# A change to a kernel

A Trainium2 kernel in raw Bass. Each change is traced through the code before it is run; then its result is given, and at the end why.

## The inputs

From the reference program:

~~~python
D_MODEL = 1024
BATCH = 1
SEQ = 512
DEPTH = 1
DEC_BATCH = 8
DEC_SEQ = 4
PAST_LEN = 256
PAGE_SIZE = 128
HEAD_DIM = 64
H_A = 4
DSA_PAIRS = ((128, 1), (512, 4), (2048, 16))
H_B_GROUP = 2
H_B = H_B_GROUP * len(DSA_PAIRS)
H_C = 6
W_A = H_A * HEAD_DIM
W_B = H_B * HEAD_DIM
W_C = H_C * HEAD_DIM
N_BRANCH = 3
MLSTM_CHUNK = 64
FORGET_BIAS = 3.0
MOBA_BLOCK = 256
MOBA_TOPK = 3
MOBA_QCHUNK = 64
REL_BUCKETS = 32
REL_MAX_DIST = 2048
D_FF = ((8 * D_MODEL + 3 * 256 - 1) // (3 * 256)) * 256
SPLIT_SIZES = (W_A, W_A, W_A, W_A, H_A, H_A, W_B, W_B, W_B, W_C, W_C, W_C, N_BRANCH * D_MODEL)
N_IN = sum(SPLIT_SIZES)
SPLIT_IDX = [int(i) for i in np.cumsum(SPLIT_SIZES)[:-1]]
EPS = 1e-6
kernel_name = 'hybrid_mlstm_dilated_moba_decoder_step'
~~~

The reference program's inputs, by name, type and shape:

~~~text
x_prompt: float32 [1, 512, 1024]
x_sample: float32 [8, 4, 1024]
state_mlstm_C: float32 [1, 8, 4, 64, 64]
state_mlstm_n: float32 [1, 8, 4, 64]
state_mlstm_m: float32 [1, 8, 4]
cache_dsa_kv1: float32 [1, 8, 128, 2, 2, 64]
cache_dsa_kv2: float32 [1, 8, 256, 2, 2, 64]
cache_dsa_kv3: float32 [1, 8, 256, 2, 2, 64]
cache_moba_k: float32 [1, 20, 128, 6, 64]
cache_moba_v: float32 [1, 20, 128, 6, 64]
page_table: int32 [8, 2]
norm_mix: float32 [1, 1024]
w_in: float32 [1, 1024, 6408]
b_if: float32 [1, 8]
mlstm_gain: float32 [1, 256]
rel_bias: float32 [32, 12]
w_br_a: float32 [1, 256, 1024]
w_br_b: float32 [1, 384, 1024]
w_br_c: float32 [1, 384, 1024]
w_out: float32 [1, 1024, 1024]
norm_ffn: float32 [1, 1024]
w_gate_up: float32 [1, 1024, 5632]
w_down: float32 [1, 2816, 1024]
norm_final: float32 [1024]
~~~

## The kernel

This version passes the check below. Parts that the changes do not touch are left out, as marked.

~~~python
from contextlib import ExitStack
import numpy as np
import concourse.bass as bass
from concourse import mybir
ALU = mybir.AluOpType
ACT = mybir.ActivationFunctionType
AXX = mybir.AxisListType.X
F32 = mybir.dt.float32
F32R = mybir.dt.float32r
P = 128
D = 1024
KD = D // P
TP, NB, TB = 512, 8, 4
TS = NB * TB
T = TP + TS
HALF = (256, T - 256)
NT = TP // P
# ... lines 18 to 25 left out
EPS = 1e-6
# ... lines 27 to 53 left out
C_ID, C_CM, C_SM, C_BM, C_NM = 0, 128, 256, 288, 296
# ... lines 55 to 79 left out
class Steps:
    def __init__(self, eng, sem):
        self.eng, self.sem, self.n = eng, sem, 0
    def do(self, ins):
        ins.then_inc(self.sem, 1)
        self.n += 1
        return self.n
    def sync(self):
        self.eng.wait_ge(self.sem, self.n)
    def then(self, ins):
        self.do(ins)
        self.sync()
class Side:
    END = 1e9
    def __init__(self, *programs):
        self.programs = [[next(p, self.END), p] for p in programs]
    def until(self, time):
        while True:
            first = min(self.programs, key=lambda p: p[0])
            if first[0] > time:
                return
            first[0] = next(first[1], self.END)
def build(nc, I, O, X):
    with ExitStack() as ctx:
# ... lines 104 to 108 left out
        def sem(name):
            if name not in sems:
                sems[name] = ctx.enter_context(nc.semaphore(name))
            return sems[name]
        class Map:
            def __init__(self, at, size=None):
                self.at = at
                self.end = top - 64 if size is None else at + size
            def __call__(self, name, shape, dt=F32):
                n = 4 * int(np.prod(shape[1:]))
                assert self.at + n <= self.end, (name, self.at, n, self.end)
                t = nc.alloc_sbuf_tensor_at(name, shape, dt, offset=self.at)
                self.at += n + (-n % 64)
                return t
        keep = Map(low)
        con = keep("con", [P, C_W])
        ident = con[:, C_ID:C_ID + P]
        rowc = keep("rowc", [HA, R_W])
        vecs = keep("vecs", [P, 26])
        ones = keep("ones", [P, P])
        rtok = keep("rtok", [P, 16])
        eps = keep("eps", [P, 1])
# ... lines 131 to 133 left out
        ssq = keep("ssq", [P, T])
        xT = keep("xT", [P, KD, T])
# ... lines 136 to 142 left out
        sq = keep("sq", [P, 2, T])
        region = keep.at
# ... lines 145 to 246 left out
        TH = T // 2
        h8_hi = Map(h_at)("h8_hi", [P, KD // 2, 8, TH], F32R)
        m = Map(region)
        s4_hi = m("s4_hi", [P, 4, 4, TH], F32R)
        h8_lo = m("h8_lo", [P, KD // 2, 8, TH], F32R)
        sv = m("sv", [P, 8, TH])
        wsum = m("wsum", [P, 2, 2, 512])
        wx_hi, wx_lo = (m(n, [P, 2, 512], F32R) for n in ("wx_hi", "wx_lo"))
        u2p5 = m("u2p5", [P, 2, TH])
        s4_lo = m("s4_lo", [P, 4, 4, TH], F32R)
# ... lines 257 to 264 stand in the diff
        w_in, w_gu, w_dn, w_out = I["w_in"][0], I["w_gate_up"][0], I["w_down"][0], I["w_out"][0]
        def rows(w, k0, k1, c0, n):
# ... lines 267 to 269 left out
        def add_load(parts, kts):
            loads.append((parts, 2 * P))
# ... lines 272 to 304 left out
        for c in range(len(KPS)):
            for m_ in range(KPS[c]):
# ... lines 307 to 309 left out
                gate_or_up("up", c, FIRST[c] + m_)
        pairs += [("down", len(KPS) - 1, j) for j in range(KD // 2)]
        NPAIR = len(pairs)
# ... lines 313 to 317 left out
                loads.append(([(0, 0, rows(w_gu, 0, KD, (D_FF if kind == "up" else 0) + 2 * j * P, 256))], 2 * P))
        def depth(n):
# ... lines 320 to 325 stand in the diff
            if n in seven:
                stream += [(n, 1, 0, d)] + held + [(n, p, 0, d) for p in ((6, 5, 7, 2) if held else (5, 6, 2, 7))]
# ... lines 328 to 334 stand in the diff
        opening = {}
        for i, it in enumerate(stream):
            opening.setdefault(it[:2], i)
# ... lines 338 to 354 left out
        def tm(i):
            return n_wout + 0.25 * i
# ... lines 357 to 360 left out
        for n, (parts, _) in enumerate(loads):
# ... lines 362 to 366 left out
        holder, before = {}, {}
# ... lines 368 to 387 left out
            mm_at.append(mm_at[-1] + len(g))
        mm_done, acc_ev, w_hi_done, w_lo_done = sem("mm_done"), sem("acc_ev"), sem("w_hi_done"), sem("w_lo_done")
# ... lines 390 to 396 stand in the diff
        for i, (n, p, k0, k1) in enumerate(stream):
            if n in seven and p in DONE:
                results_at.append((i, i + 1, n, DONE[p]))
            elif n not in seven and p[1] == 1 and k1 == depth(n):
                name = f"{p[0] + 1}{p[2]}"
                results_at.append((i, i + (3.5 if pairs[n][0] != "down" and p[0] == 0 else 1), n, name))
        assert [r[1] for r in results_at] == sorted(r[1] for r in results_at)
        evacs = {(n, name): i + 1 for i, (_, _, n, name) in enumerate(results_at)}
        evac_time = {(n, name): t for _, t, n, name in results_at}
# ... lines 406 to 411 left out
        seeds = {(n, what): i + 1 for i, (_, n, what) in enumerate(copies)}
        halves = {n: i + 1 for i, n in enumerate(sorted(seven))}
# ... lines 414 to 421 stand in the diff
            if n >= 2:
                if n - 2 in seven and name == "b":
                    eng.wait_ge(seeded, max(seeds[n - 2, "u2"], seeds[n - 2, "c"]))
                else:
                    what = {"a": "11", "b": "12", "c": "21", "e": "12" if n - 2 in seven else "22"}[name]
                    eng.wait_ge(ffn_ev, evacs[n - 2, what])
        def bank(n, name):
            return acc[:, BANK[n % 2][name], 0:TH]
# ... lines 430 to 464 left out
        N_TOK = {1: slice(TH, T), 2: slice(0, TH)}
# ... lines 466 to 480 left out
        def load_weights(sp, n):
            parts, ncol = loads[n]
# ... lines 483 to 490 left out
        def split_hi(act, w):
# ... lines 492 to 496 left out
            nc.scalar.activation(split_block(w_hi, w)[:, :, 0:c], raw_block(w)[:, :, 0:c], ACT.Copy).then_inc(w_hi_done, 1)
# ... lines 498 to 506 left out
        def products(pe, side, w, x_hi, x_lo, kx=0, part=None, late=False):
# ... lines 508 to 558 left out
        def store_tok(pool, t):
            pool.wait_ge(sem("tok_done"), 2 * t + 2)
            prompt, sample = token_place(t)
# ... lines 562 to 564 left out
            if name[1] == "b":
# ... lines 566 to 571 left out
                pool.dma_start(dst, sample).then_inc(done, 16)
            else:
# ... lines 574 to 577 left out
                pool.dma_start(dst, sample).then_inc(done, 16)
# ... lines 579 to 586 left out
        for u, (i, heads) in enumerate(units):
            off, mine = 0, []
# ... lines 589 to 652 left out
        with nc.Block() as blk:
            @blk.sync
            def _(sp):
# ... lines 656 to 702 left out
                side = Side(beside())
# ... lines 704 to 726 left out
                for i in range(NT + 1):
                    sp.wait_ge(sem("y_left"), i + 1)
                    sp.wait_ge(sem("y_right"), i + 1)
                    if i < NT:
                        sp.dma_start(o_yp[0, P * i:P * (i + 1), :], o_st[:, i, :]).then_inc(sem("y_stored"), 16)
                    else:
                        sp.dma_start(o_ys.rearrange("b t d -> (b t) d"), o_st[0:TS, i, :]).then_inc(sem("y_stored"), 16)
# ... lines 734 to 736 left out
            def _(pool):
# ... lines 738 to 836 left out
                for k in range(KD):
# ... lines 838 to 842 left out
                    else:
                        pool.wait_ge(sem("gated"), 3 * k + 2)
                        nc.gpsimd.tensor_tensor(mt[:, 0, :], mt[:, 0, :], gated_part(k, 1), ALU.add).then_inc(sem("mg_part"), 1)
# ... lines 846 to 852 left out
            def _(pe):
                def rstd_rows():
                    yield 1.3
                    pe.wait_ge(sem("pool_set"), SET["ssx"])
                    pe.wait_ge(sem("xt_dve"), 6)
                    pe.wait_ge(sem("xt_act"), 2)
                    for i in range(NT + 1):
                        n = P if i < NT else TS
                        pe.wait_ge(sem("diag_done"), i + 1)
                        out = acc[:, 6, P * i:P * i + n] if i < NT else acc[:, 7, 64:64 + TS]
                        nc.tensor.matmul(out, ones[0:n, :], diag[0:n, i, 0:n], start=True, stop=True).then_inc(sem("rstd_mm"), 1)
                def bias_rows():
                    yield 2.1
                    pe.wait_ge(sem("oh_in"), 48)
                    pe.wait_ge(sem("rstd_done"), 2)
                    nc.tensor.matmul(acc[0:HEADS, 4, 0:512], rb[:, :], oh[:, 0:512], start=True, stop=True)
                    nc.tensor.matmul(acc[0:HEADS, 5, 0:REV - 512], rb[:, :], oh[:, 512:REV],
                                     start=True, stop=True).then_inc(sem("tab_mm"), 1)
                def turn():
                    for t, w in enumerate(turns):
                        yield w + 1 + 5 / 16
                        pe.wait_ge(acc_ev, sum_at[w] + 2)
                        if t >= 1:
                            pe.wait_ge(sem("tok_done"), 2 * t)
                        src = turned_from(t)
                        for i in range(NT):
                            ins = nc.tensor.transpose(acc[:, 2, P * i:P * (i + 1)], src[:, P * i:P * (i + 1)], ident)
                        ins.then_inc(sem("tok_tr"), 1)
                        yield w + 1 + 11 / 16
                        pe.wait_ge(sem("tok_done"), 2 * t + 1)
                        nc.tensor.transpose(acc[0:TS, 2, 0:P], src[:, TP:T], ident).then_inc(sem("tok_tr"), 1)
                def mlstm():
# ... lines 885 to 893 left out
                    nc.tensor.transpose(acc[0:TS, 3, 44:48], tails[:, TS:2 * TS], ident[0:HA, 0:HA]).then_inc(sem("bytok_tr"), 1)
# ... lines 895 to 977 left out
                def dilated():
# ... lines 979 to 1024 left out
                    nc.tensor.transpose(acc[0:32, 6, 0:P], stat[:, :, :, :, :].rearrange("p s k j i -> p (s k j i)"),
                                        ident).then_inc(sem("st_tr"), 1)
# ... lines 1027 to 1059 left out
                def attention():
                    for u in range(NU + 3):
                        if u < NU:
                            yield unit_time(u, 0)
                            scores(unit_segs[u][0])
                        if 3 <= u:
                            yield unit_time(u, 0.25)
                            outputs(unit_segs[u - 3][0])
                        if 2 <= u < NU + 2:
                            yield unit_time(u, 0.75)
                            turn_p(unit_segs[u - 2][0])
                def sample():
# ... lines 1072 to 1108 left out
                def second_norm():
                    yield tm(4)
                    pe.wait_ge(sem("ssq_done"), KD)
                    for half in range(2):
                        ins = nc.tensor.matmul(acc[:, OLD[4 + half], 0:HALF[half]], ones[:, :], two(ssq, half), start=True, stop=True)
                    for i in range(NT + 1):
                        n = P if i < NT else TS
                        ins = nc.tensor.matmul(acc[0:n, OLD[4], 300 + i:301 + i], ssq[:, P * i:P * i + n], ones[:, 0:1], start=True, stop=True,
                                               skip_group_check=True)
                    ins.then_inc(sem("ssq_mm"), 1)
                def product(i):
# ... lines 1120 to 1125 left out
                    if n in seven:
# ... lines 1127 to 1130 left out
                        if p == 4:
                            pe.wait_ge(ffn_ev, evacs[n, "22"])
# ... lines 1133 to 1146 left out
                def sample_outputs():
# ... lines 1148 to 1158 left out
                    for j, (q, c) in enumerate(pv):
                        tiles, done, count = ring_tiles("v", q)
                        for b in range(NB):
# ... lines 1162 to 1166 left out
                            ins = nc.tensor.matmul(out4(q), Ppad[:, j % 2, b, :], tiles[:, NC4[q] * b + c, :],
                                                   start=b == 0 and j in (0, 4), stop=False, skip_group_check=True)
                        ins.then_inc(sem("pv_mm"), 1)
                    pe.wait_ge(sem("ptn_ev"), 1)
                    for q in range(6):
                        half, g = divmod(q, 3)
                        ins = nc.tensor.matmul(out4(q)[0:HD], PTn[:, g, HD * half:HD * (half + 1)], vn[:, P * q:P * (q + 1)],
                                               start=False, stop=q in (3, 5), skip_group_check=True)
                    ins.then_inc(sem("pv_mm"), 1)
                    yield T_SA + T_P + 0.1 + len(pv) * D_PV
                    pe.wait_ge(sem("ob_ev"), 2)
# ... lines 1178 to 1183 stand in the diff
                        ins = nc.tensor.transpose(x_bank(k, i // 2)[:, P * (i % 2):P * (i % 2 + 1)],
                                                  x_tok[:, i, P * k:P * (k + 1)], ident)
                        if i % 2 and k % 2:
# ... lines 1187 to 1190 left out
                nc.tensor.transpose(acc[:, 7, 0:26], vrow[:, :], ident[0:26, 0:26]).then_inc(sem("v_tr"), 1)
# ... lines 1192 to 1194 left out
                for k in range(KD):
                    ins = nc.tensor.transpose(acc[:, 7, TS * k:TS * (k + 1)], x_tok[0:TS, NT, P * k:P * (k + 1)],
                                              ident[0:TS, 0:TS])
                ins.then_inc(sem("xs_tr"), 1)
                x_turned(2, range(KD - 2))
# ... lines 1200 to 1206 stand in the diff
                        if half:
                            pe.wait_ge(sem("xs_lo"), 2)
                    pe.wait_ge(sem("h_lo_done"), KD * half + k + 1)
# ... lines 1210 to 1220 left out
                for w in range(n_all):
# ... lines 1222 to 1224 left out
                    elif n_merge <= w < n_wout:
                        products(pe, side, w, mg_hi, mg_lo, part=tile_split(w), late=w == n_merge)
                    else:
                        products(pe, side, w, h_hi, h_lo, part=tile_split(w))
                pe.wait_ge(b_lo, 2 * KD + 1)
                for i, (n, p, k0, k1) in enumerate(stream):
                    side.until(tm(i))
                    if i == 0:
                        pe.wait_ge(acc_ev, n_sum - 4)
                    if i == opening[1, EIGHT_P[0]]:
# ... lines 1235 to 1271 stand in the diff
                def rstd_rows():
                    yield 0.1
                    act.wait_ge(sem("h_lo_done"), KD + 4)
                    for b in (4, 5):
                        nc.scalar.copy(*x_pair(b)).then_inc(sem("xt_act"), 1)
                    squares(3), squares(NT)
                    nc.scalar.activation(ssx[:, :], ssx[:, :], ACT.Sqrt, bias=eps[:, :], scale=1.0 / D).then_inc(sem("std_done"), 1)
                    yield 1.3
                    act.wait_ge(sem("rstd_mm"), NT + 1)
                    nc.scalar.copy(rstd[:, 0:TP], acc[:, 6, :]).then_inc(sem("rstd_done"), 1)
                    nc.scalar.copy(rstd[:, TP:T], acc[:, 7, 64:64 + TS]).then_inc(sem("rstd_done"), 1)
                def turn():
# ... lines 1284 to 1305 left out
                def mlstm():
# ... lines 1307 to 1309 left out
                    nc.scalar.activation(rB[:, :], rB[:, :], ACT.Ln, bias=one[0:HA, :]).then_inc(sem("ln_done"), 1)
# ... lines 1311 to 1318 left out
                    nc.scalar.activation(e_m[0:TS, 16:20], by_tok[0:TS, 36:40], ACT.Exp, scale=-1.0).then_inc(sem("bytok_done"), 1)
# ... lines 1320 to 1322 left out
                    for u in range(HA * NT):
# ... lines 1324 to 1334 left out
                        bias = by_tok[:, HA * i + h:HA * i + h + 1]
# ... lines 1336 to 1338 left out
                        nc.scalar.activation(Wb[:, 0:P], Wb[:, 0:P], ACT.Exp, bias=bias).then_inc(sem("w_done"), 1)
                    yield T_MS + 0.4
                    act.wait_ge(sem("sw_arg"), 1)
                    for h in range(HA):
                        ins = nc.scalar.activation(W[0:TS, 1, TS * h:TS * (h + 1)], W[0:TS, 1, TS * h:TS * (h + 1)], ACT.Exp,
                                                   bias=by_tok[0:TS, 32 + h:33 + h])
# ... lines 1345 to 1350 left out
                    nc.scalar.activation(rs[:, :], rs[:, :], ACT.Sqrt, bias=eps[:, :], scale=1.0 / HD).then_inc(sem("rs_std"), 1)
# ... lines 1352 to 1358 left out
                def dilated():
# ... lines 1360 to 1421 left out
                def attention():
# ... lines 1423 to 1434 left out
                def gates():
                    for w in range(n_proj, n_merge):
                        if info[w][0] == "gate":
# ... lines 1438 to 1440 left out
                            nc.scalar.activation(gs[j % 2][:, r, :], gs[j % 2][:, r, :], ACT.Tanh, scale=0.5).then_inc(sem("g_tanh"), 1)
                def sample():
                    yield T_SA + 0.75
                    act.wait_ge(sem("new_mm"), 1)
                    nc.scalar.copy(new_s[:, :, :], acc[:, 2, 0:3 * TS].rearrange("p (g n) -> p g n", n=TS)).then_inc(sem("new_ev"), 1)
                    for n in range(len(k_steps)):
                        yield T_SA + T_QK + (n - 1.8) * D_QK
                        act.wait_ge(sem("kt_tr"), n + 1)
                        if n >= 2:
                            act.wait_ge(sem("qk4"), n - 1)
                        nc.scalar.copy(KTs[n % 2][:, 0, :], acc[:, K_BANK[n % 3], :]).then_inc(sem("kt_hi"), 1)
# ... lines 1452 to 1468 left out
                def merge():
# ... lines 1470 to 1476 left out
                    for w in range(n_proj, n_merge):
                        if info[w][0] == "br":
# ... lines 1479 to 1481 left out
                            nc.scalar.activation(mg_hi[:, k, :], mt[:, 0, :], ACT.Copy, scale=0.5).then_inc(sem("mg_hi_done"), 1)
                    for k in range(KD):
# ... lines 1484 to 1488 left out
                        nc.scalar.activation((s_tile, s_tile2)[k // 2 % 2][:, k % 2, :], xT[:, k, :], ACT.Copy, scale=vecs[:, 8 + k:9 + k]).then_inc(sem("hs_done"), 1)
                        if k >= 2:
                            act.wait_ge(sem("ssq_done"), k - 1)
                        nc.scalar.activation(sq[:, k % 2, :], xT[:, k, :], ACT.Square).then_inc(sem("sq_done"), 1)
# ... lines 1493 to 1495 left out
                def h_parts():
# ... lines 1497 to 1515 left out
                def w_highs():
                    for u, (n, p) in enumerate(operands):
                        yield made_at(u) + 0.005
                        w_ready(act, n)
                        slot_free(act, u)
                        if (n, p) in sum_made:
                            act.wait_ge(sem("w_sum"), sum_made[n, p])
                        nc.scalar.activation(w_slot(u, False), w_source(n, p), ACT.Copy).then_inc(w_hi_done, 1)
                def bank_seeds():
                    for i, n, what in copies:
# ... lines 1526 to 1534 left out
                        elif what == "u2":
                            if seven_ago[n] is not None:
                                act.wait_ge(ffn_ev, evacs[seven_ago[n], "12"])
                            src, dst = bank(n, "b"), u2p5[:, 0, :]
                        else:
                            if seven_ago[n] is not None:
                                act.wait_ge(ffn_ev, evacs[seven_ago[n], "22"])
                            src, dst = bank(n, "e"), u2p5[:, 1, :]
                        nc.scalar.copy(dst, src).then_inc(seeded, 1)
                def gating():
                    for n, (kind, c, j) in enumerate(pairs):
                        if kind == "gate":
# ... lines 1547 to 1549 left out
                            act.wait_ge(ffn_ev, evacs[n, "12" if n in seven else "22"])
                            if j >= 1:
                                act.wait_ge(sem("t_done"), 2 * j)
                            else:
                                act.wait_ge(sem("ssq_done"), KD)
                            for m in range(2):
                                nc.scalar.activation(sg[:, m, :], ga[:, m, :], ACT.Sigmoid).then_inc(sem("sg_done"), 1)
                        if kind == "up":
                            for m in range(2):
# ... lines 1559 to 1561 left out
                                act.wait_ge(ffn_ev, evacs[n, "12" if n in seven or m == 0 else "22"])
                                b_his(4 + j, slice(2 * m, 2 * m + 2), s4_hi[:, j - FIRST[c]])
                def feed():
                    yield tm(4.2)
                    act.wait_ge(sem("ssq_mm"), 1)
                    for half in range(2):
                        nc.scalar.activation(two(ssq, half), acc[:, OLD[4 + half], 0:HALF[half]], ACT.Sqrt, bias=eps[:, :],
                                             scale=1.0 / D).then_inc(sem("std_done"), 1)
# ... lines 1570 to 1576 stand in the diff
                        if k == 0:
                            nc.scalar.activation(spare[:, :], one[:, :], ACT.Sqrt)
                        act.wait_ge(ffn_ev, evacs[n, name])
                        if k >= 2:
# ... lines 1581 to 1586 stand in the diff
                    a.then(nc.scalar.activation(xsq[0:n, :], x_tok[0:n, i, :], ACT.Square, accum_out=ssx[0:n, i:i + 1]))
                def x_hi(half):
                    for k in range(KD):
                        act.wait_ge(sem("x_tr"), 4 * half + k // 2 + 1)
                        nc.scalar.activation(h_hi[:, k, HB * half:HB * (half + 1)], x_bank(k, half), ACT.Copy,
                                             scale=vecs[:, k:k + 1]).then_inc(sem("h_hi_done"), 1)
# ... lines 1593 to 1597 left out
                nc.scalar.activation(spare[:, :], one[:, :], ACT.Sqrt)
                act.wait_ge(sem("v_tr"), 1)
                nc.scalar.copy(vecs[:, :], acc[:, 7, 0:26]).then_inc(sem("vecs_done"), 1)
                act.wait_ge(sem("pool_set"), SET["ssx"])
                squares(0)
                act.wait_ge(sem("vecs_done"), 1)
                split_hi(act, 0)
                x_hi(0)
                act.wait_ge(sem("xs_tr"), 1)
                nc.scalar.copy(xT[:, :, TP:T], acc[:, 7, 0:KD * TS].rearrange("p (k n) -> p k n", n=TS)).then_inc(sem("xs_ev"), 1)
# ... lines 1608 to 1626 stand in the diff
                def evac(w, half):
                    if w < n_proj:
                        name, i = kinds[w]
# ... lines 1630 to 1632 left out
                        if name == "if":
                            both = two(v_st[:, 0, :], half)
                            v.then(nc.vector.tensor_copy(both[0:36], src[HD:HD + 36]))
                            v.then(nc.vector.tensor_tensor(both[0:36], src[0:36], both[0:36], ALU.add))
# ... lines 1637 to 1678 left out
                    elif w < n_merge:
                        k = info[w][1]
                        g, n = gs[(k // 2) % 2], k % 2
                        for c in ((0,) if half == 0 else (1, 2)):
# ... lines 1683 to 1687 left out
                            for hf in range(2):
                                idx, src, ready = summed(w, 2 * c + hf)
                                dve.wait_ge(mm_done, ready)
                                nc.vector.scalar_tensor_tensor(two(gated_part(k, c), hf), two(g[:, 2 * c + n, :], hf), 1.0, src,
                                                               ALU.add, ALU.mult).then_inc(acc_ev, 1)
                            dve.wait_ge(acc_ev, summed(w, 2 * c + 1)[0] + 1)
                            nc.vector.nop().then_inc(sem("gated"), 1)
                        if half == 1 and k >= KD - 2:
                            dve.wait_ge(sem("mg_part"), k - KD + 3)
                            nc.vector.tensor_tensor(mt[:, 0, :], mt[:, 0, :], gated_part(k, 2), ALU.add).then_inc(sem("mg_done"), 1)
                    elif w < n_wout:
# ... lines 1699 to 1701 left out
                        nc.vector.tensor_tensor(two(xT[:, k, :], half), src, two(xT[:, k, :], half), ALU.add).then_inc(acc_ev, 1)
                        if half == 0 and k:
                            add_squares(k - 1, 0)
                def add_squares(k, base):
                    dve.wait_ge(sem("sq_done"), base + k + 1)
                    if k == 0:
                        nc.vector.tensor_copy(ssq[:, :], sq[:, 0, :]).then_inc(sem("ssq_done"), 1)
                    else:
                        dve.wait_ge(sem("ssq_done"), base + k)
                        nc.vector.tensor_tensor(ssq[:, :], ssq[:, :], sq[:, k % 2, :], ALU.add).then_inc(sem("ssq_done"), 1)
# ... lines 1712 to 1731 left out
                def h_parts():
# ... lines 1733 to 1758 left out
                def w_sums():
                    for time, n, p in term_order:
# ... lines 1761 to 1774 left out
                        nc.vector.tensor_tensor(*terms, ALU.add).then_inc(sem("w_sum"), 1)
                def w_lows():
                    for u, (n, p) in enumerate(operands):
                        yield made_at(u) + 0.01
                        dve.wait_ge(w_hi_done, n_wout + u + 1)
                        nc.vector.tensor_tensor(w_slot(u, True), w_source(n, p), w_slot(u, False).bitcast(F32),
                                                ALU.subtract).then_inc(w_lo_done, 1)
                def results():
# ... lines 1783 to 1786 left out
                    for i, time, n, name in results_at:
# ... lines 1788 to 1792 left out
                        if n not in last_of.values():
                            if kind == "gate" and j:
# ... lines 1795 to 1797 left out
                                else:
                                    dve.wait_ge(ffn_ev, evacs[up, "22"])
# ... lines 1800 to 1804 left out
                            if kind == "down" and c:
                                dve.wait_ge(ffn_ev, evacs[pairs.index(("down", c - 1, j)), "22"])
# ... lines 1807 to 1823 left out
                        ins.then_inc(ffn_ev, 1)
                def over_rms():
                    for k in range(KD):
                        n = pairs.index(("down", 0, k // 2))
                        yield tm(opening[n, EIGHT_P[0]] - 3 + 1.2 * (k % 2))
                        if k == 0:
                            dve.wait_ge(sem("hs_done"), KD)
                            dve.wait_ge(sem("sq_done"), KD)
                        v.do(nc.vector.tensor_tensor(xT[:, k, :], xT[:, k, :], ssq[:, :], ALU.mult))
                def second_half():
                    for n in sorted(seven):
                        kind = pairs[n][0]
                        yield lag(n, 1.1)
                        dve.wait_ge(ffn_ev, evacs[n, "12"])
                        if kind == "gate":
                            x = ga[:, :, 0:TH]
                            nc.vector.tensor_tensor(x, x, rstd[:, 0:TH].unsqueeze(1).broadcast_to([P, 2, TH]), ALU.mult).then_inc(ffn_n2, 1)
                        else:
                            x = s_tile[:, :, 0:TH]
                            nc.vector.tensor_tensor(x, x, ga[:, :, 0:TH], ALU.mult).then_inc(ffn_n2, 1)
                def gated_up():
                    for n, (kind, c, j) in enumerate(pairs):
                        if kind == "gate":
                            yield lag(n, T_GATE if n else 4.8)
                            for m in range(2):
                                dve.wait_ge(sem("sg_done"), 2 * j + m + 1)
                                nc.vector.tensor_tensor(ga[:, m, :], ga[:, m, :], sg[:, m, :], ALU.mult).then_inc(sem("t_done"), 1)
                        elif kind == "up":
                            for m in range(2):
                                yield part_time(n, m) + 0.25 * 0.8
                                dve.wait_ge(b_hi, 2 * KD + 9 + 2 * j + m + 1)
                                b_low(4 + j, slice(2 * m, 2 * m + 2), s4_hi[:, j - FIRST[c]], s4_lo[:, j - FIRST[c]])
# ... lines 1856 to 1869 stand in the diff
                        dve.wait_ge(sem("y_hi_done"), i + 1)
                        nc.vector.tensor_tensor(y_part(y_lo, n), y_made(n), y_part(y_hi, n).bitcast(F32),
# ... lines 1872 to 1879 left out
                def rstd_rows():
                    yield 0.5
                    dve.wait_ge(sem("std_done"), 1)
                    v.then(nc.vector.reciprocal(ssx[:, :], ssx[:, :]))
                    for i in range(NT + 1):
                        nc.vector.tensor_scalar(diag[:, i, :], ident, ssx[:, i:i + 1], None, ALU.mult).then_inc(sem("diag_done"), 1)
                    dve.wait_ge(sem("rstd_done"), 2)
                def bias_rows():
                    yield 2.54
                    dve.wait_ge(sem("tab_mm"), 1)
                    nc.vector.tensor_tensor(tab[:, 0:512], acc[0:HEADS, 4, 0:512], bmask[:, 0:512], ALU.add).then_inc(sem("tab_ev"), 1)
                    nc.vector.tensor_tensor(tab[:, 512:REV], acc[0:HEADS, 5, 0:REV - 512], bmask[:, 512:REV],
                                            ALU.add).then_inc(sem("tab_ev"), 1)
                    nc.vector.tensor_tensor(tab[:, REV:REV + P], acc[0:HEADS, 4, 3:512:NT], bmask[:, 3:512:NT], ALU.add).then_inc(sem("tab_ev"), 1)
                    nc.vector.memset(tab[:, REV + P:REV + FAR_U], NEG).then_inc(sem("tab_ev"), 1)
                def mlstm():
# ... lines 1896 to 1932 left out
                    def arg(u):
# ... lines 1934 to 1938 left out
                        nc.vector.tensor_tensor(W[:, u % 2, 0:P], G[:, h, P * i:P * (i + 1)], con[:, C_CM:C_CM + P],
                                                ALU.add).then_inc(sem("w_arg"), 1)
# ... lines 1941 to 1991 left out
                    nc.vector.tensor_tensor(Swt.rearrange("p (h t) -> p h t", t=TS),
                                            acc[0:TS, 3, 0:HA * TS].rearrange("p (h t) -> p h t", t=TS),
                                            con[0:TS, C_SM:C_SM + TS].unsqueeze(1).broadcast_to([TS, HA, TS]),
                                            ALU.add).then_inc(sem("sw_arg"), 1)
# ... lines 1996 to 2056 left out
                def dilated():
                    for u in range(ND + 1):
                        if u < ND:
# ... lines 2060 to 2069 left out
                            bias = (TTn[:, :, 2 * P - P * keys_of(u):2 * P] if near(u) else
                                    TTf[:, :, :].rearrange("p (j g) n -> p j (g n)", j=2))
                            nc.vector.tensor_tensor(view, pair_view(acc[:, 3 + u % 3, :], u), bias, ALU.add).then_inc(sem("s_used"), 1)
# ... lines 2073 to 2087 left out
                def factors():
                    mine = [st_row[:, s, 0, :].rearrange("r (n a) -> r n a", a=NT) for s in range(2)]
# ... lines 2090 to 2113 left out
                def biased(u):
# ... lines 2115 to 2125 left out
                    nc.vector.tensor_tensor(scores_in(u)[:, off:off + w], acc[:, 3 + n % 3, 0:w],
                                            bias_of(h, c0, w), ALU.add).then_inc(sem("s_used"), 1)
# ... lines 2128 to 2142 left out
                def attention():
                    for u in range(NU + 3):
                        if u < NU:
                            yield unit_time(u, 0.3)
                            biased(u)
                        if 3 <= u:
                            yield unit_time(u, 0.5)
                            collect(unit_segs[u - 3][0])
                        if 1 <= u < NU + 1:
                            yield unit_time(u, 0.6)
                            normal(u - 1)
                def sample():
# ... lines 2155 to 2175 left out
                def queries():
                    for m, q in enumerate(Q_ORDER):
# ... lines 2178 to 2182 left out
                        parts = []
# ... lines 2184 to 2259 left out
                nc.vector.memset(rtok[:, :], 1.0).then_inc(sem("rt_done"), 1)
# ... lines 2261 to 2281 left out
                x_kept(3)
                x_lo(1)
                split_lo(dve, 1)
# ... lines 2285 to 2291 stand in the diff
                        split_lo(dve, w + 1)
                    side.until(w + 0.5)
                    if w == 0:
                        split_lo(dve, 2)
                    evac(w, 0)
# ... lines 2297 to 2315 stand in the diff
    (1, NB, HA, HD, HD), (1, NB, HA, HD), (1, NB, HA),
    (1, 1, 128, 2, 2, HD), (1, 1, 512, 2, 2, HD), (1, 1, 512, 2, 2, HD),
# ... lines 2318 to 2324 left out
    arrays.update(con=wide_constants(), rowc=row_constants(), scan=scan_constants(), oh=bias_selectors(), bmask=bias_masks())
# ... lines 2326 to 2337 left out
~~~

## The check

Each version is built for the chip and then run in the instruction-level simulator with its race detector on. The run must end, and the outputs must be finite and agree with the reference within bounds. A version can fail by a data race, a semaphore race, a deadlock, NaN or inf, wrong values, a read of memory that it has not written, or a refusal by the build. The simulator fills memory that was never written with NaN and refuses most reads of bytes that still belong to an earlier tile.

## Change 1, to the kernel above

~~~diff
--- before.py
+++ after.py
@@ -257,8 +257,9 @@
         ga = m("ga", [P, 2, T])
         sv2 = m("sv2", [P, 4, TH])
         sg = sq
-        o_st = Map(region)("o_st", [P, NT + 1, D])
-        rt = Map(region + 4 * (NT + 1) * D)("rt", [P, 8])
+        m = Map(region + 16 * 4 * TH, 32 * 4 * TH)
+        o_st = m("o_st", [P, NT + 1, D])
+        rt = m("rt", [P, 8])
         acc = ctx.enter_context(nc.psum_tensor("acc", [P, 8, 512], F32))
         def two(ap, half):
             return ap[:, HALF[0] * half:HALF[0] + HALF[1] * half]
@@ -320,6 +321,7 @@
             return KPS[pairs[n][1]] if pairs[n][0] == "down" else KD // 2
         SPLIT = (0, NPAIR - KD // 2)
         EIGHT_P = [(m_, h, half) for m_ in range(2) for h in range(2) for half in (1, 2)]
+        LAST_P = [(m_, h, half) for half in (2, 1) for m_ in range(2) for h in range(2)]
         stream, held = [], []
         for n in range(NPAIR):
             d = depth(n)
@@ -328,7 +330,7 @@
                 held = [(n, 4, 0, d), (n, 3, 0, d)]
             else:
                 parts = [(0, d - 1), (d - 1, d)] if n in SPLIT else [(0, d)]
-                mine = [(n, p) + part for part in parts for p in EIGHT_P]
+                mine = [(n, p) + part for part in parts for p in (LAST_P if n == NPAIR - 1 else EIGHT_P)]
                 stream += mine[:2] + held + mine[2:]
                 held = []
         pos = {it[:2]: i for i, it in enumerate(stream)}
@@ -390,7 +392,7 @@
         OLD = [(n_sum + t) % 6 for t in range(6)]
         BANK = ({"a": 6, "e": 7, "b": OLD[0], "c": OLD[1]}, {"a": OLD[2], "b": OLD[3], "c": OLD[4], "e": OLD[5]})
         RT = OLD[0]
-        Y_BANKS = [b for b in (0, 2, 4) if b != RT - RT % 2]
+        Y_BANKS = ((6, 7), (OLD[3], OLD[5]), (6, 7), (OLD[1], OLD[2]), (OLD[3], OLD[5]))
         products_done = mm_at[n_wout]
         DONE = {7: "22", 2: "11", 4: "21", 3: "12"}
         results_at = []
@@ -414,8 +416,8 @@
         seven_ago = {n: max([o for o in seven if o < n], default=None) for n in seven}
         ffn_ev, seeded, ffn_n2 = sem("ffn_ev"), sem("seeded"), sem("ffn_n2")
         b_lo, b_hi = sem("h_lo_done"), sem("h_hi_done")
-        def y_bank(i):
-            return (6, Y_BANKS[0], Y_BANKS[1], 6, Y_BANKS[0])[i]
+        LAST = opening[NPAIR - 1, LAST_P[0]]
+        ROWS = (range(2), range(2, NT + 1))
         def place(n, name):
             return {"11": "a", "12": "e", "21": "c", "22": "c"}[name] if n in seven else {"11": "a", "12": "b", "21": "c", "22": "e"}[name]
         def bank_free(eng, n, name):
@@ -1178,6 +1180,33 @@
                     for q in range(6):
                         ins = nc.tensor.transpose(acc[:, 3, HD * q:HD * (q + 1)], o_smp[:, q, :], ident[0:HD, 0:HD])
                     ins.then_inc(sem("ob_tr"), 1)
+                def out_rows(i):
+                    return P if i < NT else TS
+                def y_turned(i, ks):
+                    n = out_rows(i)
+                    for k in ks:
+                        ins = nc.tensor.transpose(acc[0:n, Y_BANKS[i][k // 4], P * (k % 4):P * (k % 4 + 1)],
+                                                  xT[:, k, P * i:P * i + n], ident)
+                    return ins
+                def row_sums(part, squares):
+                    for i in ROWS[part]:
+                        n = out_rows(i)
+                        ins = nc.tensor.matmul(acc[0:n, RT, i:i + 1], squares[:, P * i:P * i + n], ones[:, 0:1],
+                                               start=i == 0 and squares is ssq, stop=False, skip_group_check=True)
+                    return ins
+                def first_rows():
+                    yield tm(LAST + 5)
+                    pe.wait_ge(ffn_ev, evacs[NPAIR - 2, "22"])
+                    pe.wait_ge(sem("ssq_done"), KD + KD - 2)
+                    row_sums(0, ssq)
+                    pe.wait_ge(sem("sq_done"), KD + KD)
+                    row_sums(0, sq[:, 0, :])
+                    row_sums(0, sq[:, 1, :]).then_inc(sem("rt_mm"), 1)
+                    pe.wait_ge(sem("xg_done"), KD)
+                    y_turned(0, range(KD)).then_inc(sem("y_tr"), 1)
+                    yield tm(LAST + 6)
+                    pe.wait_ge(ffn_ev, evacs[NPAIR - 1, "22"])
+                    y_turned(1, range(KD)).then_inc(sem("y_tr"), 1)
                 def x_turned(i, ks):
                     pe.wait_ge(sem(f"x_in{i}"), 16)
                     for k in ks:
@@ -1200,7 +1229,7 @@
                 pe.wait_ge(sem("xs_ev"), 1)
                 x_turned(2, range(KD - 2, KD))
                 x_turned(3, range(KD))
-                side = Side(rstd_rows(), bias_rows(), turn(), mlstm(), dilated(), attention(), sample(), sample_outputs(), second_norm())
+                side = Side(rstd_rows(), bias_rows(), turn(), mlstm(), dilated(), attention(), sample(), sample_outputs(), second_norm(), first_rows())
                 def first_tile(half, k):
                     if k == 0:
                         pe.wait_ge(sem("xt_dve"), 1 + half)
@@ -1235,37 +1264,21 @@
                         pe.wait_ge(acc_ev, n_sum)
                         pe.wait_ge(sem("std_done"), 5)
                     product(i)
-                def out_rows(i):
-                    return P if i < NT else TS
-                def y_turned(i, ks):
-                    n = out_rows(i)
-                    for k in ks:
-                        ins = nc.tensor.transpose(acc[0:n, y_bank(i) + k // 4, P * (k % 4):P * (k % 4 + 1)],
-                                                  xT[:, k, P * i:P * i + n], ident)
-                    return ins
-                pe.wait_ge(ffn_ev, evacs[NPAIR - 2, "22"])
-                pe.wait_ge(sem("ssq_done"), KD + KD - 1)
-                for i in range(NT + 1):
-                    n = out_rows(i)
-                    nc.tensor.matmul(acc[0:n, RT, i:i + 1], ssq[:, P * i:P * i + n], ones[:, 0:1], start=i == 0, stop=False,
-                                     skip_group_check=True)
-                pe.wait_ge(sem("xg_done"), KD - 1)
-                y_turned(0, range(4))
-                pe.wait_ge(sem("sq_done"), KD + KD)
-                for i in range(NT + 1):
-                    n = out_rows(i)
-                    ins = nc.tensor.matmul(acc[0:n, RT, i:i + 1], sq[:, (KD - 1) % 2, P * i:P * i + n], ones[:, 0:1],
-                                           start=False, stop=True, skip_group_check=True)
-                ins.then_inc(sem("rt_mm"), 1)
-                y_turned(0, range(4, KD - 1))
-                pe.wait_ge(sem("xg_done"), KD)
-                y_turned(0, range(KD - 1, KD)).then_inc(sem("y_tr"), 1)
-                pe.wait_ge(ffn_ev, len(results_at))
-                for i in range(1, NT + 1):
-                    if i >= 3:
-                        pe.wait_ge(sem("y_left"), i - 2)
-                        pe.wait_ge(sem("y_right"), i - 2)
-                    y_turned(i, range(KD)).then_inc(sem("y_tr"), 1)
+                row_sums(1, ssq)
+                pe.wait_ge(sem("sq_done"), KD + KD + 1)
+                row_sums(1, sq[:, 0, :])
+                pe.wait_ge(sem("y_left"), 1)
+                pe.wait_ge(sem("y_right"), 1)
+                y_turned(2, range(KD - 2))
+                pe.wait_ge(sem("sq_done"), KD + KD + 2)
+                row_sums(1, sq[:, 1, :]).then_inc(sem("rt_mm"), 1)
+                pe.wait_ge(sem("xg_done"), KD + 2)
+                y_turned(2, range(KD - 2, KD)).then_inc(sem("y_tr"), 1)
+                pe.wait_ge(ffn_ev, evacs[NPAIR - 1, "11"])
+                y_turned(3, range(KD)).then_inc(sem("y_tr"), 1)
+                pe.wait_ge(sem("y_left"), 2)
+                pe.wait_ge(sem("y_right"), 2)
+                y_turned(4, range(KD)).then_inc(sem("y_tr"), 1)
             @blk.scalar
             def _(act):
                 a = Steps(act, sem("act_step"))
@@ -1570,7 +1583,7 @@
                     for n, c in ((P, slice(0, NT)), (TS, slice(NT, NT + 1))):
                         nc.scalar.activation(rtok[0:n, c], acc[0:n, OLD[4], 300 + c.start:300 + c.stop], ACT.Sqrt, bias=eps[0:n, :],
                                              scale=1.0 / D).then_inc(sem("std_done"), 1)
-                    for k in range(KD):
+                    for k in range(KD - 2):
                         n = NPAIR - KD // 2 + k // 2
                         name = ("12", "22")[k % 2]
                         yield tm(evac_time[n, name] + 0.3)
@@ -1581,6 +1594,31 @@
                             act.wait_ge(sem("ssq_done"), KD + k - 1)
                         nc.scalar.activation(sq[:, k % 2, :], xT[:, k, :], ACT.Square).then_inc(sem("sq_done"), 1)
                         nc.scalar.activation(xT[:, k, :], xT[:, k, :], ACT.Copy, scale=vecs[:, 16 + k:17 + k]).then_inc(sem("xg_done"), 1)
+                    for half in (2, 1):
+                        for k in (KD - 2, KD - 1):
+                            name = f"{k % 2 + 1}{half}"
+                            x = xT[:, k, N_TOK[half]]
+                            yield tm(evac_time[NPAIR - 1, name] + 0.3)
+                            act.wait_ge(ffn_ev, evacs[NPAIR - 1, name])
+                            act.wait_ge(sem("ssq_done"), KD + k - 1)
+                            nc.scalar.activation(sq[:, k % 2, N_TOK[half]], x, ACT.Square).then_inc(sem("sq_done"), 1)
+                            nc.scalar.activation(x, x, ACT.Copy, scale=vecs[:, 16 + k:17 + k]).then_inc(sem("xg_done"), 1)
+                def root(part):
+                    act.wait_ge(sem("rt_done"), (2, 5)[part])
+                    c = slice(ROWS[part].start, ROWS[part].stop)
+                    nc.scalar.activation(rt[:, c], rt[:, c], ACT.Sqrt).then_inc(sem("rt_std"), 1)
+                def left_scaled(i):
+                    n = P if i < NT else TS
+                    act.wait_ge(sem("rt_done"), 3 if i in ROWS[0] else 6)
+                    act.wait_ge(sem("y_tr"), i + 1)
+                    nc.scalar.activation(o_st[0:n, i, 0:512], acc[0:n, Y_BANKS[i][0], :], ACT.Copy, scale=rt[0:n, i:i + 1]).then_inc(sem("y_left"), 1)
+                def first_rows():
+                    yield tm(LAST + 5.35)
+                    root(0)
+                    yield tm(LAST + 5.5)
+                    left_scaled(0)
+                    yield tm(LAST + 6.6)
+                    left_scaled(1)
                 def squares(i):
                     n = P if i < NT else TS
                     act.wait_ge(sem(f"x_in{i}"), 16)
@@ -1608,19 +1646,15 @@
                 squares(1), squares(2)
                 x_hi(1)
                 side = Side(rstd_rows(), turn(), mlstm(), dilated(), attention(), gates(), sample(), sample_low(), sample_softmax(), merge(), h_parts(),
-                            bank_seeds(), w_highs(), gating(), feed())
+                            bank_seeds(), w_highs(), gating(), feed(), first_rows())
                 for w in range(n_all):
                     side.until(w + 0.05)
                     if w + 1 < n_all:
                         split_hi(act, w + 1)
                 side.until(Side.END / 2)
-                act.wait_ge(sem("rt_done"), 3)
-                nc.scalar.activation(rt[:, 0:NT + 1], rt[:, 0:NT + 1], ACT.Sqrt, bias=eps[:, :], scale=1.0 / D).then_inc(sem("rt_std"), 1)
-                act.wait_ge(sem("rt_done"), 4)
-                for i in range(NT + 1):
-                    n = P if i < NT else TS
-                    act.wait_ge(sem("y_tr"), i + 1)
-                    nc.scalar.activation(o_st[0:n, i, 0:512], acc[0:n, y_bank(i), :], ACT.Copy, scale=rt[0:n, i:i + 1]).then_inc(sem("y_left"), 1)
+                root(1)
+                for i in ROWS[1]:
+                    left_scaled(i)
             @blk.vector
             def _(dve):
                 v = Steps(dve, sem("dve_step"))
@@ -1856,14 +1890,37 @@
                 def squares_added():
                     yield tm(opening[NPAIR - KD // 2 + 1, EIGHT_P[0]] + 2.5)
                     dve.wait_ge(sem("std_done"), 5)
-                    v.then(nc.vector.reciprocal(rtok[:, 0:NT + 1], rtok[:, 0:NT + 1]))
-                    v.do(nc.vector.tensor_tensor(rtok[:, 8:8 + NT + 1], rtok[:, 0:NT + 1], rtok[:, 0:NT + 1], ALU.mult))
+                    v.do(nc.vector.scalar_tensor_tensor(rtok[:, 8:8 + NT + 1], rtok[:, 0:NT + 1], EPS, rtok[:, 0:NT + 1], ALU.mult, ALU.mult))
                     dve.wait_ge(mm_done, products_done + opening[NPAIR - KD // 2 + 1, EIGHT_P[0]] + 1)
                     v.do(nc.vector.memset(rt[:, :], 1.0))
-                    for k in range(KD - 1):
+                    for k in range(KD - 2):
                         n = NPAIR - KD // 2 + k // 2
                         yield tm(evac_time[n, ("12", "22")[k % 2]] + 1.2)
                         add_squares(k, KD)
+                def mean_square(n, c):
+                    nc.vector.scalar_tensor_tensor(rt[0:n, c], acc[0:n, RT, c], 1.0 / D, rtok[0:n, 8 + c.start:8 + c.stop],
+                                                   ALU.mult, ALU.add).then_inc(sem("rt_done"), 1)
+                def inverse(part):
+                    c = slice(ROWS[part].start, ROWS[part].stop)
+                    dve.wait_ge(sem("rt_std"), part + 1)
+                    nc.vector.reciprocal(rt[:, c], rt[:, c]).then_inc(sem("rt_done"), 1)
+                def right_scaled(i):
+                    n = P if i < NT else TS
+                    dve.wait_ge(sem("rt_done"), 3 if i in ROWS[0] else 6)
+                    dve.wait_ge(sem("y_tr"), i + 1)
+                    nc.vector.tensor_scalar(o_st[0:n, i, 512:D], acc[0:n, Y_BANKS[i][1], :], rt[0:n, i:i + 1], None,
+                                            ALU.mult).then_inc(sem("y_right"), 1)
+                def first_rows():
+                    yield tm(LAST + 5.3)
+                    v.sync()
+                    dve.wait_ge(sem("rt_mm"), 1)
+                    mean_square(P, slice(0, 2))
+                    yield tm(LAST + 5.4)
+                    inverse(0)
+                    yield tm(LAST + 5.5)
+                    right_scaled(0)
+                    yield tm(LAST + 6.5)
+                    right_scaled(1)
                 def merge():
                     for i, n in enumerate(Y_PART):
                         yield T_SA + T_P + len(pv) * D_PV + (0.12, 0.12, 0.2, 0.2, 0.21, 0.4, 0.5, 0.6, 0.9)[i]
@@ -2285,7 +2342,7 @@
                 x_kept(6)
                 x_kept(7)
                 side = Side(rstd_rows(), bias_rows(), mlstm(), dilated(), factors(), attention(), sample(), queries(), keys_low(), sample_sums(), sample_softmax(), sample_collect(), sample_back(), merge(),
-                            h_parts(), results(), w_sums(), w_lows(), second_half(), gated_up(), squares_added(), over_rms())
+                            h_parts(), results(), w_sums(), w_lows(), second_half(), gated_up(), squares_added(), over_rms(), first_rows())
                 for w in range(n_all):
                     side.until(w + 0.25)
                     if 2 <= w < n_all - 1:
@@ -2297,19 +2354,12 @@
                     side.until(w + 1)
                     evac(w, 1)
                 side.until(Side.END / 2)
-                v.sync()
-                dve.wait_ge(sem("rt_mm"), 1)
-                nc.vector.tensor_tensor(rt[:, 0:NT], acc[:, RT, 0:NT], rtok[:, 8:8 + NT], ALU.mult).then_inc(sem("rt_done"), 1)
-                nc.vector.tensor_tensor(rt[0:TS, NT:NT + 1], acc[0:TS, RT, NT:NT + 1], rtok[0:TS, 8 + NT:9 + NT], ALU.mult).then_inc(sem("rt_done"), 1)
-                dve.wait_ge(sem("rt_std"), 1)
-                v.then(nc.vector.reciprocal(rt[:, 0:NT + 1], rt[:, 0:NT + 1]))
-                nc.vector.tensor_tensor(rt[:, 0:NT + 1], rt[:, 0:NT + 1], rtok[:, 0:NT + 1], ALU.mult).then_inc(sem("rt_done"), 1)
-                dve.wait_ge(sem("rt_done"), 4)
-                for i in range(NT + 1):
-                    n = P if i < NT else TS
-                    dve.wait_ge(sem("y_tr"), i + 1)
-                    nc.vector.tensor_scalar(o_st[0:n, i, 512:D], acc[0:n, y_bank(i) + 1, :], rt[0:n, i:i + 1], None,
-                                            ALU.mult).then_inc(sem("y_right"), 1)
+                dve.wait_ge(sem("rt_mm"), 2)
+                mean_square(P, slice(2, NT))
+                mean_square(TS, slice(NT, NT + 1))
+                inverse(1)
+                for i in ROWS[1]:
+                    right_scaled(i)
     return nc
 OUT_SHAPES = [
     (1, TP, D), (NB, TB, D), (1, 1, HA, HD, HD), (1, 1, HA, HD), (1, 1, HA),
~~~

### Trace

1. The diff, in order.
- Hunk 1 moves `o_st` and `rt` to `region + 16*4*TH` with a size limit.
- Hunks 2 and 3 add `LAST_P`, so the last pair does half 2 first.
- Hunks 4 and 5 set new `Y_BANKS` pairs and add `LAST` and `ROWS`.
- The PE hunks move the row sums and the turns of the first two tiles into `first_rows`, a side program, and write a new tail.
- The ACT hunks split the last two k by halves and add `root`, `left_scaled` and `first_rows`.
- The DVE hunks change `rtok[:, 8:13]`, add `mean_square`, `inverse`, `right_scaled` and `first_rows`, and rewrite the tail.

2. Space. TH = 272. `s4_hi` is 16·272·4 = 17408 bytes, a multiple of 64, so the new map begins exactly at `h8_lo`, whose size is 32·4·272 = 34816. `o_st` takes 5·1024·4 = 20480 and `rt` 32, so both fit. `s4_hi`, still an operand of the last products, is now untouched. Could a PE read of `h8_lo` be open when `o_st` is written? The writers wait on `y_tr`, which the PE raises after the gate and up products. The Trainium skill says matmuls complete in program order. The `rt` memset still waits on `mm_done` from a down pair. The overlay is safe.

3. The order of the last pair. `LAST_P` is (0,0,2),(0,1,2),(1,0,2),(1,1,2), then the same with half 1. Results come where `p[1] == 1`: "12" at LAST+1, "22" at +3, "11" at +5, "21" at +7. The sorted assertion holds. `N_TOK[2]` is tokens 0:272, so tiles 0 and 1 (0:256) are complete after "22"; tile 2 (256:384) needs both halves. Down pairs are looked up by `EIGHT_P[0]` elsewhere, so they are not in `seven`, and nothing held remains at the end. The operand waits, slot count and slot release inside `product` are left out.

4. Banks. D_FF = 2816 gives 11 gate and 11 up pairs; downs come in fours, so NPAIR is even and NPAIR-1 odd. Its banks are a = OLD2, b = OLD3, c = OLD4, e = OLD5; NPAIR-2 used 6, 7, OLD0, OLD1.
- Tile 0 in (6,7) and RT in OLD0 follow `evacs[NPAIR - 2, "22"]`, the last of that pair.
- Tile 1 in (OLD3, OLD5) follows `evacs[NPAIR - 1, "22"]`, which also follows "12".
- Tile 2 in (6,7) follows `y_left` and `y_right` at 1.
- Tile 3 in (OLD1, OLD2) follows evac "11".
- Tile 4 in (OLD3, OLD5) follows both counts at 2.

Each reuse has its wait.

5. Squares. The ACT loop now runs k = 0..5, giving `sq_done` KD+6; half 2 then adds KD+7 and 2KD, half 1 adds 2KD+1 and 2KD+2. DVE adds six, so `ssq_done` ends at 2KD-2, the value the PE awaits. Slot 0 for k = 6 waits for KD+5, the add of k = 4; slot 1 for k = 7 waits for KD+6. Part 0 reads `sq` at 0:256 after 2KD. Part 1 reads 256:544 of slot 0 after 2KD+1 and slot 1 after 2KD+2. Tokens 256:272 came from half 2. ACT's half-1 writes begin at 272, so they miss the PE's part 0 read.

6. `xg_done` is KD-2 after the loop, KD after half 2, KD+2 after half 1. Tiles 0 and 1 need KD; tile 2 takes k 0..5 first and k 6, 7 after KD+2; tiles 3 and 4 come later still. The counts match.

7. Does `root(0)` wait for ever? It needs `rt_done` at 2, while `mean_square` for part 0 raises it only once. The line `nc.vector.memset(rtok[:, :], 1.0).then_inc(sem("rt_done"), 1)` supplies the first count. So it runs 1, 2 (mean), 3 (inverse), 4 and 5 (two means), 6 (inverse). The waits 2, 3, 5, 6 and `rt_std` 1, 2 fit, with one incrementing engine per semaphore.

8. Mutual waiting. By the side times PE runs part 0 at LAST+5, needing ACT's LAST+4.3 work. DVE's mean follows at 5.3, root at 5.35, inverse at 5.4, both scalings at 5.5. Evac "11" comes around LAST+6, ACT's half 1 at 6.3, tile 1 scaling at 6.5 and 6.6. PE waits on "22" directly only for tile 1, at LAST+6. The tail waits on work that precedes it on both engines. No cycle appears in the printed lines.

9. Values. The stream was multiplied by std in `over_rms`. `rtok[:, 0:5]` stays std and column 8 onward becomes EPS·std². Then sum/D + EPS·std², square root and reciprocal give the factor for x·std directly: the same quantity as before. `v.sync()` precedes the first mean and covers the `v.do` writes of `rtok` and `rt`. Column 4 beyond partition 31 holds the memset 1.0, so `root(1)` on 128 rows stays finite.

10. Accumulation in RT. Only i = 0 with `ssq` has `start`; it covers 128 partitions and clears the bank's bits. Columns 1 to 4 then overwrite on their first write, even the late part 1 columns, and add afterwards. No other group starts in OLD0. `stop=False` throughout matters little: the Trainium skill says `last_mm` has no observable effect, and `skip_group_check` is set. One PSUM input per `scalar_tensor_tensor` is legal.

11. Same bank, two engines: DVE reads RT columns 0:2 in `mean_square`; PE later writes columns 2:5 in `row_sums(1, ssq)`. Is that pair ordered? The intervening printed waits are `xg_done` at KD, which ACT raises at LAST+4.3, and evac "22", which DVE issues before the mean. Only the next wait, `sq_done` at 2KD+1, follows evac "11" and therefore the mean. So the first part 1 sums have no printed semaphore edge to that read. The bytes are disjoint, and between them the PE runs tile 0's turns, three products, tile 1's turns and the wait for "22", while the short read needs only `rt_mm`. An actual overlap in time is very unlikely, though a bank-wide check of ordering alone could object.

12. DVE at part 1 reads columns 2:5 after `rt_mm` 2; the PE writes nothing more to OLD0. Output DMAs still wait for both scalings of their tile.

13. Weighing: the counts, banks, values and aliasing agree. The riskiest new access is part 1's first write into the RT bank beside the earlier mean; disjoint columns and the three products between keep it apart, and the following sums are closed by `sq_done` at 2KD+1. The unseen operand handling under `LAST_P` leaves some doubt. The forecast is that the version should pass, with a race as the main alternative.

Verdict before the run: it passes the check (chance of passing: 73 in 100).

### Result

The version failed with a data race.

~~~text
PsumBankConflict: PSUM bank conflict (core 0): PE WRITE(acc) and the earlier DVE READ(acc) both use PSUM bank 4, partitions 0-31, and nothing orders them: the earlier instruction is DVE instruction #1192 and engine PE is only synchronized with DVE instructions through #1191.
Prior Instruction I-14428 : DVE TensorScalarPtr wait:S[rt_mm]>=1 out=[dt.float32@rt_164_set:[[8, 128], [1, 2]]] in=[dt.float32@acc_set+2048:[[4096, 128], [1, 2]], 0.0009765625, dt.float32@rtok_53_set+8:[[16, 128], [1, 2]]] op0=AluOpType.mult reverse0=False op1=AluOpType.add reverse1=False apply_transpose=False is_tensor_scalar_addr=False is_scalar_tensor_tensor=True is_tensor_tensor_scan=False negate_second_output=False  update:S[rt_done]++1
Current Instruction I-9740 :  PE Matmult out=[dt.float32@acc_set+2050:[[4096, 128], [1, 1]]] in=[dt.float32@ones_52_set:[[128, 128], [1, 1]], dt.float32@ssq_58_set+256:[[544, 128], [1, 128]]] start_tensor_calc=False stop_tensor_calc=False tile_size=(128, 128) tile_position=(0, 0) 
Prior Instruction Traceback:
  File
~~~

## Trying a fix

Step 11 found this fault. The PE write is the first `row_sums(1, ssq)` matmul, at 2050 (column 2 of bank 4, `RT`). DVE read #1192 is `mean_square(P, slice(0, 2))`, at 2048, and PE is synchronized only through #1191. The repair is a PE wait on the mean's `rt_done` count, 2.

~~~diff
--- before.py
+++ after.py
@@ -1265,4 +1265,5 @@
                         pe.wait_ge(sem("std_done"), 5)
                     product(i)
+                pe.wait_ge(sem("rt_done"), 2)
                 row_sums(1, ssq)
                 pe.wait_ge(sem("sq_done"), KD + KD + 1)
~~~

The `rtok` memset raises `rt_done` to 1 and the first mean to 2, so the wait puts the bank 4 read before every part 1 write. The mean needs only `rt_mm` at 1, raised before the tail, so no cycle arises. Later increments come from DVE after the counted ones. The other bank reuses have printed waits. What remains is a hidden fault further down the new tail, such as the never-stopped group in `RT` or a wrong value. Chance of passing: 87 in 100.

The patched version passed the check.

The run confirms that the `rt_done` wait cures the fault in the simulator; the patched version was not run on a chip. It gives up only the freedom to start the part 1 sums before the first mean is done, and every part of the change stays. The forecast's "The mean needs only `rt_mm` at 1" is incomplete: `v.sync()` stands before it too, on DVE's own steps, so the case against a cycle holds.

## Why change 1 failed

The deciding rule is in the message, and the Trainium skill's PSUM page states it too: PSUM is guarded by bank and 32-partition quadrant, so disjoint columns do not help. Before change 1, `rt_mm` was raised only after all sums in `RT`, so no later sum could meet DVE's read.

On a chip only accesses that coincide collide; then the read mostly returns wrong data. Whether these two would coincide was not run.

The trace in hindsight. Step 11 found the pair, saw that "the first part 1 sums have no printed semaphore edge to that read", and then excused it: "The bytes are disjoint" and "An actual overlap in time is very unlikely". It assumed that distinct columns and elapsed work can stand for an order. Step 13 repeated the error with "disjoint columns and the three products between keep it apart".

The printed lines pointed to the fault: `row_sums(1, ssq)` stands before the wait for `sq_done` at `KD + KD + 1`, and the failing version prints no `rt_done` wait on the PE. The counts of steps 5 to 7 hold in the patched version.

To carry over. When one accumulation bank's sums are split so that a reader starts before the later columns are written, look for an order from that reader back to the next PE write, by one semaphore or by a chain of them through another engine, for each bank and quadrant that both touch; disjoint columns and intervening work do not replace it.
